# A change to a kernel

A Trainium2 kernel in raw Bass. Each change is traced through the code before it is run; then its result is given, and at the end why.

## The inputs

From the reference program:

~~~python
D_MODEL = 1024
BATCH = 1
SEQ = 256
DEPTH = 2
N_MIXERS = 2
N_HGRN_LAYERS = (DEPTH + 1) // 2
N_DSA_LAYERS = DEPTH // 2
HGRN_EXPAND = 128
HGRN_HEADS = D_MODEL // HGRN_EXPAND
HGRN_DK = HGRN_EXPAND
HGRN_DV = D_MODEL // HGRN_HEADS
HGRN_CHUNK = 32
ATT_HEADS = 16
ATT_HEAD_DIM = D_MODEL // ATT_HEADS
ATT_KV_HEADS = 2
ATT_GROUP = ATT_HEADS // ATT_KV_HEADS
IDX_HEADS = 8
IDX_HEAD_DIM = 64
TOPK_MAX = 256
Q_BLOCK = 128
DSA_SPLITS = (ATT_HEADS * ATT_HEAD_DIM, ATT_KV_HEADS * ATT_HEAD_DIM, ATT_KV_HEADS * ATT_HEAD_DIM,
              IDX_HEADS * IDX_HEAD_DIM, IDX_HEAD_DIM, IDX_HEADS)
DSA_IN_WIDTH = sum(DSA_SPLITS)
REL_BUCKETS = 32
REL_MAX_DIST = 128
D_FF = 2816
CONV_WIDTH = 3
EPS = 1e-6
NEG_BIG = -1e30
TINY = 1e-30
N_EVEN = (DEPTH + 1) // 2
N_ODD = DEPTH // 2
N_NORMS = 6
D_FF_2 = ((8 * D_MODEL // 3 + 127) // 128) * 128
FFN_RES = 0.5
SB_HEADS = 8
SB_HEAD_DIM = 64
SB_WIDTH = SB_HEADS * SB_HEAD_DIM
SB_BLOCK = 128
CONV_CH = D_MODEL // 2
def setup_inputs(seed=0):
    out = dict(first_inputs(seed))
    for name, value in second_inputs(seed + 1).items():
        if name != "x":
            out[name + "_2"] = value
    return out
def setup_inputs(seed=0):
    import zlib
    import numpy as np
    out = dict(_drawn_inputs(seed))
    spreads = {}
    factors = {'gla_b_gate_2': 8.0}
    for name, (base, spread) in spreads.items():
        noise = np.random.default_rng([zlib.crc32(name.encode()), seed]).standard_normal(out[name].shape)
        drawn = base * np.exp(spread * noise) if base else spread * noise
        out[name] = __import__('jax').numpy.asarray(drawn.astype(out[name].dtype))
    for name, factor in factors.items():
        out[name] = (out[name] * factor).astype(out[name].dtype)
    return out
~~~

## The kernel

This version passes the check below. Parts that the changes do not touch are left out, as marked.

~~~python
from contextlib import ExitStack
import math
import numpy as np
import concourse.bass as bass
from concourse import mybir
F32 = mybir.dt.float32
F32R = mybir.dt.float32r
BF16 = mybir.dt.bfloat16
U8 = mybir.dt.uint8
ALU = mybir.AluOpType
ACT = mybir.ActivationFunctionType
AX_X = mybir.AxisListType.X
P = 128
D = 1024
SEQ = 256
NTB = SEQ // P
NK = D // P
FF = 2816
SLAB = 256
NF = FF // SLAB
RING = 4
# ... lines 22 to 28 left out
ATT_HEADS = 16
IDX_HEADS = 8
# ... lines 31 to 47 left out
EACH = [slice(c, c + 1, 1) for c in range(NK)]
PAIRS = [slice(c, c + 2, 1) for c in range(0, NK, 2)]
HYB_QK = ((0, 0), (1, 2), (2, 1), (3, 3))
HYB_INPUT, HYB_GATE = 6 * SLAB, 8 * SLAB
# ... lines 52 to 58 stand in the diff
HALF_K = NK // 2
HGRN_PAIRS = ((0, 1), (2, 3), (0, 1), (2, 3))
GLA_PAIRS = ((3, 0), (1, 2), (3, 0))
NEXT_PIECES = (2, 2, 1, 2, 1)
HGRN_OUT, DSA_OUT, HYB_OUT, GLA_OUT = (2, 3, 0, 1), (0, 1, 2, 3), (0, 1, 2, 3), (1, 2, 3, 0)
FFN_SLOTS = [(2, 3, 0, 1), (0, 1, 2, 3), (2, 3, 0, 1), (0, 1, 2, 3), (2, 3, 0, 1), (1, 2, 3, 0)]
AT_BANKS, HEADS_BANK, TURNED_BANK = ((0, 1), (2, 3)), (0, 4), 6
IDENT, CAUSAL, STRICT, TRI, ONES, ONEHOT, ZEROS = 0, 128, 256, 384, 512, 640, 1024
# ... lines 67 to 93 left out
    def __call__(self, sem, more=1):
        self.n[sem] = self.n.get(sem, 0) + more
        return self.n[sem]
class Uses:
    def __init__(self):
        self.uses = [0] * RING
        self.dmas = [0] * RING
    def take(self, slot, dmas=1):
        u = self.uses[slot]
        self.uses[slot] += 1
        self.dmas[slot] += 16 * dmas
        return u, self.dmas[slot]
# ... lines 106 to 108 left out
def build(nc, A, out):
    with ExitStack() as ctx:
        def sb(name, shape, dt=F32):
            return ctx.enter_context(nc.sbuf_tensor(name, shape, dt))
        def sem(name):
            return ctx.enter_context(nc.semaphore(name))
        raw = [sb(f"raw{s}", [P, 2048]) for s in range(RING)]
        w_hi = [sb(f"w_hi{s}", [P, 2048], F32R) for s in range(RING)]
        w_lo = [sb(f"w_lo{s}", [P, 2048], F32R) for s in range(RING)]
# ... lines 118 to 128 left out
        ps = ctx.enter_context(nc.psum_tensor("ps", [P, 8, 512], F32))
        bias_dram = nc.dram_tensor("bias_rows", (ATT_HEADS, BIAS_ROWS, DISTS), F32, kind="Internal").ap()
        ident = const[:, IDENT:IDENT + P]
# ... lines 132 to 151 left out
        def words(a, n):
            return arena[:, a:a + n]
# ... lines 154 to 163 left out
        for name, src in [
            ("attn_norm", A["attn_norm"].rearrange("l (c p) -> (l c) p", p=P)),
            ("ffn_norm", A["ffn_norm"].rearrange("l (c p) -> (l c) p", p=P)),
            ("hgrn_gate_norm", A["hgrn_gate_norm"]),
            ("hgrn_lower_bounds", A["hgrn_lower_bounds"].rearrange("l (c p) -> (l c) p", p=P)),
            ("norm_g_2", A["norm_g_2"].rearrange("l g (c p) -> (l g c) p", p=P)),
# ... lines 170 to 196 left out
        hi_done = [sem(f"hi_done{s}") for s in range(RING)]
        slab_ready = [sem(f"slab_ready{s}") for s in range(RING)]
        slab_used = [sem(f"slab_used{s}") for s in range(RING)]
# ... lines 200 to 209 left out
        xn_ready, turned, x_hi_done, x_ready = sem("xn_ready"), sem("turned"), sem("x_hi_done"), sem("x_ready")
        proj_free = [sem(f"proj_free{s}") for s in range(RING)]
# ... lines 212 to 230 left out
        gate_rank, gate_mm, gate_x, gate_ln = sem("gate_rank"), sem("gate_mm"), sem("gate_x"), sem("gate_ln")
# ... lines 232 to 237 stand in the diff
            sem("sb_z"), sem("sb_min"), sem("sb_ln"), sem("sb_sp"), sem("sb_rest"), sem("sb_w"), sem("sb_pv"))
# ... lines 239 to 244 left out
        def col_slab(w, c0, n=SLAB):
            return w[:, bass.ds(c0, n)].rearrange("(c p) n -> p c n", p=P)
        def row_slab(w, r0):
            return w[bass.ds(r0, SLAB), :].rearrange("(c p) n -> p c n", p=P)
        def raw_cols(s, a=0, n=SLAB):
            return raw[s][:, :].rearrange("p (c n) -> p c n", c=NK)[:, :, a:a + n]
        def raw_rows(s):
            return raw[s][:, :].rearrange("p (c n) -> p c n", c=2)
        def wide_slab(w, c0, part):
# ... lines 254 to 259 stand in the diff
                    for g in range(2)]
# ... lines 261 to 263 left out
        FFNS = [ffn_w[0], ffn_w[1], ffn1_w[0], ffn2_w[0], ffn1_w[1], ffn2_w[1]]
        hgrn_in, hgrn_out = A["hgrn_w_in"][0], A["hgrn_w_out"][0]
# ... lines 266 to 272 stand in the diff
                k=words(8192, 2048), decay=words(10240, 2048), qt=words(12288, 2048), scores=words(14336, 2048),
                cross=words(2048, 1024), sq=[words(10240, 1024), words(11264, 1024)], near=words(11264, 1024))
        def gla_views():
            return dict(
                q=words(0, 1024), k=words(1024, 1024), v=proj[:, 4:8, :], gate=words(4096, 2048),
                x=words(6656, 1024), f=words(6656, 1024), decay=words(8704, 1024), e=words(9728, 1024),
                qt=words(10752, 1024), scores=words(12800, 1024), cross=words(13824, 512),
# ... lines 280 to 289 stand in the diff
                mask=words(6144, 512).rearrange("p (b s) -> p b s", b=2),
# ... lines 291 to 322 left out
        def turned_chunks(tb, g, base=4):
# ... lines 324 to 333 left out
        def _(sp):
            ring = Uses()
            def load(slot, pieces):
                u, _ = ring.take(slot, len(pieces))
                sp.wait_ge(slab_ready[slot], u + 1)
                for dst, src in pieces:
                    sp.dma_start(dst, src).then_inc(raw_full[slot], 16)
# ... lines 341 to 358 left out
            def load_out(w, slots, order):
                for s in order:
                    load(s, [(raw_rows(s), row_slab(w, slots.index(s) * SLAB))])
# ... lines 362 to 383 left out
            def load_ffn(f):
# ... lines 385 to 391 left out
                with sp.Fori(0, NF - 2) as i:
                    sp.wait_ge(slab_ready[c], i + (ring.uses[c] + 1))
                    sp.dma_start(raw_cols(c), col_slab(up, i * SLAB + 2 * SLAB)).then_inc(raw_full[c], 16)
                    sp.wait_ge(slab_ready[d], i + (ring.uses[d] + 1))
                    sp.dma_start(raw_cols(d), col_slab(up, i * SLAB + (FF + 2 * SLAB))).then_inc(raw_full[d], 16)
                    sp.wait_ge(slab_ready[a], i + (ring.uses[a] + 1))
# ... lines 398 to 405 left out
            for p0, t, k, src in row_src[1:]:
                sp.dma_start(rows[p0:p0 + k, t, :], src).then_inc(rows_in, 16)
# ... lines 408 to 412 left out
            load_four_columns(hgrn_in, 0, 1)
# ... lines 414 to 432 stand in the diff
            for c in range(CONV_CHUNKS):
                s = 2 + c % 2
                load(s, [(raw_cols(s, at, P), col_slab(hyb_in, col0 + c * P, P)) for at, col0 in ((0, HYB_INPUT), (P, HYB_GATE))])
            for s, col0 in HYB_QK:
                load(s, [(raw_cols(s), col_slab(hyb_in, col0 * SLAB))])
# ... lines 438 to 455 left out
        def _(pool):
            ring = Uses()
            def low(slot, u):
                pool.wait_ge(hi_done[slot], u + 1)
                pool.tensor_tensor(w_lo[slot][:, :], raw[slot][:, :], w_hi[slot][:, :].bitcast(F32), ALU.subtract)\
                    .then_inc(slab_ready[slot], 1)
            def low_one(slot):
                u, _ = ring.take(slot)
                low(slot, u)
# ... lines 465 to 470 left out
            def ffn_elsewhere(f):
# ... lines 472 to 474 left out
                ring.skip(c, NF - 1)
                ring.skip(d, NF - 1)
            pool.memset(eps_col, EPS).then_inc(eps_set, 1)
            pool.memset(zeros, 0.0).then_inc(zeros_set, 1)
            ring.skip(0, 4)
# ... lines 480 to 486 stand in the diff
            for tb in range(NTB):
# ... lines 488 to 490 left out
                for g in range(0, ATT_HEADS, 4):
                    S = (tb + 1) * P
# ... lines 493 to 499 stand in the diff
            for s in range(RING):
                ring.skip(s, 1)
            for s in (2, 3, 0, 1, 2, 3):
                low_one(s)
# ... lines 504 to 508 left out
            for j in range(POOL_TAPS):
                k = CONV_TAPS - POOL_TAPS + j
                src, w = hyb["pad"][:, c, k:k + SEQ], col("conv_dw_w_2", k * 4 + c)
                if j == 0:
                    pool.tensor_scalar(more, src, w, None, ALU.mult).then_inc(cv_more, 1)
                else:
                    if j > 1:
                        pool.wait_ge(cv_more, j)
                    pool.tensor_scalar(product, src, w, None, ALU.mult).then_inc(cv_product, 1)
# ... lines 518 to 524 left out
        def _(act):
            ring, want = Uses(), Tally()
            made = [0] * RING
            def link(ins):
                ins.then_inc(act_step, 1)
                act.wait_ge(act_step, want(act_step))
            def high(slot, u, full):
                act.wait_ge(raw_full[slot], full)
                act.wait_ge(slab_used[slot], u + 1)
                act.activation(w_hi[slot][:, :], raw[slot][:, :], ACT.Copy).then_inc(hi_done[slot], 1)
            def high_one(slot, dmas=1):
                high(slot, *ring.take(slot, dmas))
            def high_part(slot, part, cut=1024, dmas=1, first_done=None):
                if part == 0:
                    u, full = ring.take(slot, dmas)
                    act.wait_ge(raw_full[slot], full)
                    act.wait_ge(slab_used[slot], u + 1)
                at = slice(0, cut) if part == 0 else slice(cut, 2048)
                ins = act.activation(w_hi[slot][:, at], raw[slot][:, at], ACT.Copy)
                if part == 1:
                    ins.then_inc(hi_done[slot], 1)
# ... lines 546 to 553 left out
            def all_copied():
                for s in range(RING):
                    act.wait_ge(proj_free[s], made[s] + 1)
            def evacuate(s, dst, scale=1.0, func=ACT.Copy, bank=None):
                act.wait_ge(slab_used[s], ring.uses[s] + 1)
                ins = act.activation(dst, ps[:, 4 + s if bank is None else bank, :], func, scale=scale).then_inc(proj_free[s], 1)
                made[s] += 1
                return ins
            def evacuate_pair(pair, dst, func=ACT.Copy, banks=None):
                act.wait_ge(slab_used[pair[1]], ring.uses[pair[1]] + 1)
                for tb, s in enumerate(pair):
                    src = ps[:, 4 + s if banks is None else banks[tb], :].rearrange("p (j c) -> p j c", j=2)
                    act.activation(dst[:, :, tb * SLAB:tb * SLAB + SLAB], src, func).then_inc(proj_free[s], 1)
# ... lines 567 to 616 left out
            def ffn(conv, f_conv, f):
                a, b_, c_, d = FFN_SLOTS[f]
# ... lines 619 to 652 left out
                def first_taps(g, i):
                    for b in range(2):
# ... lines 655 to 657 left out
                        act.activation(ff_c[:, b, g, :], ff_u[:, b, g, :], ACT.Identity, bias=cols[:, bass.ds(cb, 1)],
                                       scale=cols[:, bass.ds(c, 1)]).then_inc(first_tap[g][b], 1)
# ... lines 660 to 717 left out
                ring.skip(a, NF - 1)
                ring.skip(c_, NF - 2)
                ring.skip(d, NF - 2)
                high_one(b_)
                if f < len(FFNS) - 1:
                    high_one(c_, NEXT_PIECES[f])
                if conv:
                    alone(NF - 1, True)
                else:
                    gates(NF - 1)
                    ups(NF - 1)
                    split(0, NF - 1, True)
                    split(1, NF - 1, True)
                if f < len(FFNS) - 1:
                    high_one(d, NEXT_PIECES[f])
                preload(ACT.Sqrt)
            act.dma_start(ident, A["shape_const"][:, IDENT:IDENT + P]).then_inc(first_in, 16)
            p0, t, k, src = row_src[0]
            act.dma_start(rows[p0:p0 + k, t, :], src).then_inc(first_in, 16)
# ... lines 737 to 740 left out
            def columns(a, z, times):
                act.wait_ge(rows_turned, times)
                act.activation(cols[:, a:z], ps[:, 0:2, :].rearrange("p b n -> p (b n)")[:, a:z], ACT.Copy).then_inc(cols_ready, 1)
# ... lines 744 to 794 left out
            def normed_ffn(f, norm, updates, conv=False, f_conv=0, after_out=True, last=None, half=False, gain=None, first=True):
                a, b_, c_, _ = FFN_SLOTS[f]
# ... lines 797 to 830 left out
            high_one(2)
# ... lines 832 to 840 stand in the diff
            q_words = words(0, 2048).rearrange("p (s n) -> p s n", s=RING)
# ... lines 842 to 845 left out
                index_relu(bank)
# ... lines 847 to 860 stand in the diff
            high_one(3)
            UNITS = NTB * ATT_HEADS
            def exps(n):
                S = (n // ATT_HEADS + 1) * P
                act.wait_ge(at_max, n + 1)
                logit = dsa["a"][n // 2 % 4][:, n % 2, 0:S]
                act.activation(logit, logit, ACT.Exp, scale=-1.0,
                               bias=dsa["att_min"][:, n:n + 1], accum_out=dsa["att_sum"][:, n:n + 1]).then_inc(at_exp, 1)
# ... lines 869 to 1022 left out
        def _(dve):
# ... lines 1024 to 1027 left out
            def link(ins):
                ins.then_inc(dve_step, 1)
                dve.wait_ge(dve_step, want(dve_step))
            def flat(bank, n=1):
                return ps[:, bank:bank + n, :].rearrange("p b n -> p (b n)")
            def copy_product(s, at, parts=(P, 512), scale=1.0, bank=None):
                used[s] += 1
                made[s] += 1
                dve.wait_ge(slab_used[s], used[s] + 1)
                dst, src = arena[0:parts[0], at:at + parts[1]], ps[0:parts[0], 4 + s if bank is None else bank, 0:parts[1]]
                dve.tensor_scalar(dst, src, scale, None, ALU.mult).then_inc(proj_free[s], 1)
# ... lines 1039 to 1075 left out
            def scaled_block(tb, between=lambda: None, eps_added=False):
                if not eps_added:
                    add_eps(tb, EPS)
                between()
                r = inverse_rms(tb)
                for half in range(2):
                    at = slice(half * 512, half * 512 + 512)
                    dve.tensor_scalar(xn[:, tb, at], h[:, tb, at], r, None, ALU.mult).then_inc(xn_ready, 1)
# ... lines 1084 to 1098 left out
            def gain_half(tb, last, eps, half):
# ... lines 1100 to 1106 left out
                dve.tensor_tensor(xn[:, tb, at], flat(2 * tb + half), gain_row[:, at], ALU.mult).then_inc(y_gained, 1)
# ... lines 1108 to 1128 left out
                final_half(tb, 0)
                final_half(tb, 1)
            def out_used():
                for s in range(RING):
                    used[s] += 1
            def low_one(slot):
                u, _ = lows.take(slot)
                dve.wait_ge(hi_done[slot], u + 1)
                dve.tensor_tensor(w_lo[slot][:, :], raw[slot][:, :], w_hi[slot][:, :].bitcast(F32), ALU.subtract)\
                    .then_inc(slab_ready[slot], 1)
            def low_part(slot, part):
                at = slice(0, 1280) if part == 0 else slice(1280, 2048)
                if part == 0:
                    u, _ = lows.take(slot)
                    dve.wait_ge(hi_done[slot], u + 1)
                ins = dve.tensor_tensor(w_lo[slot][:, at], raw[slot][:, at], w_hi[slot][:, at].bitcast(F32), ALU.subtract)
                if part == 1:
                    ins.then_inc(slab_ready[slot], 1)
            def low_piece(slot, piece):
                at = slice(piece * 512, piece * 512 + 512)
                if piece == 0:
                    u, _ = lows.take(slot)
                    dve.wait_ge(hi_done[slot], u + 1)
                ins = dve.tensor_tensor(w_lo[slot][:, at], raw[slot][:, at], w_hi[slot][:, at].bitcast(F32), ALU.subtract)
                if piece == 3:
                    ins.then_inc(slab_ready[slot], 1)
            def low_half(slot, part):
                at = slice(part * 1024, part * 1024 + 1024)
                if part == 0:
                    dve.wait_ge(gate_high, 1)
                else:
                    u, _ = lows.take(slot)
                    dve.wait_ge(hi_done[slot], u + 1)
# ... lines 1162 to 1166 left out
            def residual_ffn(f, norm, out_slots, normed=False, first=True):
# ... lines 1168 to 1190 left out
                scaled_block(1, eps_added=not first)
                split_normed(1, *norm)
            def after_ffn(f, norm, normed=False, early=None):
                last, d = FFN_SLOTS[f][1], FFN_SLOTS[f][3]
                if not normed:
                    add_block(0, last)
                    low_piece(d, 0)
                    scaled_block(0, lambda: low_piece(d, 1))
                    add_half(1, last, 0)
                    split_normed(0, *norm, {4: lambda: add_half(1, last, 1)})
                    scaled_block(1)
                    low_piece(d, 2)
                    split_normed(1, *norm)
                    low_piece(d, 3)
                else:
                    dve.wait_ge(gain_in, want(gain_in, 16))
                    gain_block(0, last, 4.0 * EPS)
                    add_normed_block(0)
                    scaled_block(0, lambda: low_part(d, 1))
# ... lines 1210 to 1218 left out
            def ffn(conv, f_conv, f):
                a, b_, c_, d = FFN_SLOTS[f]
# ... lines 1221 to 1224 left out
                def low(slot, u):
                    dve.wait_ge(hi_done[slot], u)
                    dve.tensor_tensor(w_lo[slot][:, :], raw[slot][:, :], w_hi[slot][:, :].bitcast(F32), ALU.subtract)\
                        .then_inc(slab_ready[slot], 1)
                def gated(i, b, up):
# ... lines 1230 to 1232 left out
                    dve.tensor_tensor(ff_g[:, b, :], ff_s[:, b, :], up, ALU.mult).then_inc(gt_done[b], 1)
# ... lines 1234 to 1324 left out
                lows.skip(c_, NF - 2)
                lows.skip(d, NF - 2)
                lows.skip(a, NF - 2)
                low_one(b_)
                if conv:
                    body(NF - 1, 0, 2, True)
                else:
                    last_body(NF - 1)
                if f < len(FFNS) - 1:
                    low_one(c_)
                    if f > 1:
                        low_part(d, 0)
                used[a] += NF
                used[b_] += 2
                used[c_] += NF - 1
# ... lines 1340 to 1344 left out
            def linear_attention(la, H, dv, groups, gains, value_lows, elsewhere, low_after, last_lows):
# ... lines 1346 to 1358 left out
                def masked(n, g):
# ... lines 1360 to 1364 left out
                    src = ps[:, 2 * (n % 2) + g, 0:H * 64].rearrange("p (b n m) -> p b n m", b=H, m=m)
# ... lines 1366 to 1491 left out
            for s in range(RING):
# ... lines 1493 to 1497 left out
                dve.wait_ge(proj_free[s], made[s] + 1)
# ... lines 1499 to 1509 left out
            ffn(True, 0, 0)
# ... lines 1511 to 1535 stand in the diff
                for hd in range(IDX_HEADS):
                    w = dsa["w_scaled"][:, tb * IDX_HEADS + hd:tb * IDX_HEADS + hd + 1]
                    bank, at = (2 * (1 + hd // 4) + hd % 2, hd // 2 % 2) if tb else (hd % 2, hd // 2)
                    dve.wait_ge(ix_relu, bank + 1)
                    r = dsa["relu"][:, bank, at * S:at * S + S]
                    if hd == 0:
                        dve.tensor_scalar(score, r, w, None, ALU.mult).then_inc(ix_acc, 1)
                    else:
                        dve.wait_ge(ix_acc, tb * IDX_HEADS + hd)
                        dve.scalar_tensor_tensor(score, r, w, score, ALU.mult, ALU.add).then_inc(ix_acc, 1)
            low_one(0)
            dve.wait_ge(ix_acc, NTB * IDX_HEADS)
            for tb in range(NTB):
                S = (tb + 1) * P
# ... lines 1550 to 1552 left out
                rest, src = dsa["rest"][:, 0:S], score
                for _ in range(TOP_K // 8):
                    link(dve.max(top8, src))
                    link(dve.match_replace(rest, top8, src, TAKEN))
                    src = rest
# ... lines 1558 to 1560 left out
                dve.tensor_tensor(diag, diag, const[:, CAUSAL:CAUSAL + P], ALU.subtract).then_inc(at_mask, 1)
            UNITS = NTB * ATT_HEADS
            def logits(n):
                tb, hd = divmod(n, ATT_HEADS)
                S = (tb + 1) * P
# ... lines 1566 to 1575 left out
            def copy_turned(pair):
                S = (pair // (ATT_HEADS // 2) + 1) * P
# ... lines 1578 to 1771 left out
        def _(pe):
            used, made, want = [0] * RING, [0] * RING, Tally()
            def three(out_ap, a, b, start, stop):
                (a_hi, a_lo), (b_hi, b_lo) = a, b
                pe.matmul(out_ap, a_hi, b_hi, start=start, stop=False, skip_group_check=True)
                pe.matmul(out_ap, a_hi, b_lo, start=False, stop=False, skip_group_check=True)
                return pe.matmul(out_ap, a_lo, b_hi, start=False, stop=stop, skip_group_check=True)
            def with_high(out_ap, a_hi, b, start):
                b_hi, b_lo = b
                pe.matmul(out_ap, a_hi, b_hi, start=start, stop=False, skip_group_check=True)
                pe.matmul(out_ap, a_hi, b_lo, start=False, stop=False, skip_group_check=True)
            def with_low(out_ap, a_lo, b_hi, stop):
                return pe.matmul(out_ap, a_lo, b_hi, start=False, stop=stop, skip_group_check=True)
            def weights(s, a, n):
                return w_hi[s][:, a:a + n], w_lo[s][:, a:a + n]
            def acts(k, a=0, n=SEQ):
                return x_hi[:, k, a:a + n], x_lo[:, k, a:a + n]
            def features(s, bank, a, n, at, fresh=None, halves_at=None):
                out_ap = ps[0:n, bank, at:at + SEQ]
                for k0 in range(0, NK, 2):
                    if halves_at is not None and k0 == HALF_K:
                        pe.wait_ge(slab_ready[s], halves_at)
                    if fresh is None:
                        for k in (k0, k0 + 1):
                            ins = three(out_ap, weights(s, k * SLAB + a, n), acts(k), k == 0, k == NK - 1)
                        continue
                    if bank >= 4:
                        pe.wait_ge(x_ready, fresh + 2 * (bank - 4) + 2)
                    for k in (k0, k0 + 1):
                        pe.wait_ge(x_hi_done, fresh + k + 1)
                        for j, w in enumerate(weights(s, k * SLAB + a, n)):
                            pe.matmul(out_ap, w, x_hi[:, k, :], start=k == 0 and j == 0, stop=False, skip_group_check=True)
                    for k in (k0, k0 + 1):
                        pe.wait_ge(x_ready, fresh + k + 1)
# ... lines 1806 to 1822 stand in the diff
            def project_four(how, n, fresh=None):
                with pe.Fori(0, n) as i:
                    for s in range(RING):
                        pe.wait_ge(slab_ready[s], i + (used[s] + 2))
                        pe.wait_ge(proj_free[s], i + (made[s] + 1))
                        (how(s) if s or fresh is None else how(s, fresh)).then_inc(slab_used[s], 1)
# ... lines 1829 to 1831 left out
            def begin(s):
                pe.wait_ge(slab_ready[s], used[s] + 2)
                pe.wait_ge(proj_free[s], made[s] + 1)
                used[s] += 1
                made[s] += 1
# ... lines 1837 to 1848 stand in the diff
                        k = part * HALF_K + kk
# ... lines 1850 to 1864 stand in the diff
                    if part == 0:
                        for q in pair:
# ... lines 1867 to 1873 stand in the diff
                for s in range(RING):
                    pe.wait_ge(proj_free[s], made[s] + 1)
            def x_new(n=NK):
                return want(x_ready, n) - n
            def x_split(n=NK):
                pe.wait_ge(x_ready, want(x_ready, n))
# ... lines 1880 to 1883 left out
            def turn_block(tb, base=4):
                for c in range(NK):
                    if c % 4 == 0:
                        pe.wait_ge(xn_ready, want(xn_ready))
                    at = tb * SEQ + c % 2 * P
                    ins = pe.transpose(ps[:, base + c // 2, at:at + P], xn[:, tb, c * P:c * P + P], ident)
                    if c % 2 == 1:
                        ins.then_inc(turned, 1)
            def project_block(slots, need, tb, ks, at={}, begin=0, end=NK - 1):
                for k in ks:
                    s, kk = slots[k // 2], k % 2
# ... lines 1895 to 1898 left out
                    banks = [ps[:, 2 * tb + half, :] for half in range(2)]
# ... lines 1900 to 1931 left out
            def ffn(f, late=False, before_end=lambda: None):
                a, b_, c_, d = FFN_SLOTS[f]
                q0, s0, conv = f * NF, sums_before(f), f < 2
                x0, x1 = x_new(), x_new()
# ... lines 1936 to 2157 left out
            pe.wait_ge(proj_free[0], made[0] + 1)
# ... lines 2159 to 2164 left out
            project_four(feature_slab, 1)
            la = hgrn_views()
            linear_attention(la, HG_HEADS, P, [(pair, part, tb) for pair in HGRN_PAIRS for part in range(2) for tb in range(NTB)], 2,
                             (2,) * len(LEVELS))
# ... lines 2169 to 2183 stand in the diff
                per = 512 // S
                if pair == 2:
                    pe.wait_ge(ix_relu, 2)
                for i in range(per):
                    for odd in range(2):
                        hd = (max(pair - 1, 0) * per + i) * 2 + odd
                        ins = pe.matmul(ps[:, 2 * pair % 4 + odd, i * S:i * S + S],
                                        dsa["qi"][odd * 64:odd * 64 + 64, hd // 2, tb * P:tb * P + P],
                                        dsa["ki"][odd * 64:odd * 64 + 64, 0:S], start=True, stop=True, skip_group_check=True)
# ... lines 2193 to 2195 left out
            begin(0)
# ... lines 2197 to 2209 stand in the diff
            PAIRS_IN_BLOCK = ATT_HEADS // 2
            def queries_keys(pair):
                tb, c = divmod(pair, PAIRS_IN_BLOCK)
                S = (tb + 1) * P
# ... lines 2214 to 2216 left out
                if c == 2 * (RING - 1):
                    pe.wait_ge(proj_free[0], made[0] + 1)
# ... lines 2219 to 2225 stand in the diff
            def turn_probs(pair):
                tb = pair // PAIRS_IN_BLOCK
# ... lines 2228 to 2235 left out
            def values(pair):
                tb, c = divmod(pair, PAIRS_IN_BLOCK)
                if pair == 0:
                    pe.wait_ge(proj_free[0], made[0] + 1)
                pe.wait_ge(at_pt, pair + 1)
                kv = c // (PAIRS_IN_BLOCK // 2) * 64
# ... lines 2242 to 2287 left out
            for l in range(2):
                turn_block(0)
                if l == 0:
                    hyb = hyb_views()
                    x0, x1 = x_new(), x_new()
# ... lines 2293 to 2449 left out
~~~

## The check

Each version is built for the chip and then run in the instruction-level simulator with its race detector on. The run must end, and the outputs must be finite and agree with the reference within bounds. A version can fail by a data race, a semaphore race, a deadlock, NaN or inf, wrong values, a read of memory that it has not written, or a refusal by the build. The simulator fills memory that was never written with NaN and refuses most reads of bytes that still belong to an earlier tile.

## Change 1, to the kernel above

~~~diff
--- before.py
+++ after.py
@@ -52,7 +52,8 @@
 GATE_BANK, INPUT_BANK = (2, 4, 2, 4), (3, 6, 3, 6)
 GLA_REST = (0, 1, 2, 3)
 FIRST_BANK = 2
-DSA_QUERIES, DSA_KEYS = ((0, 0), (1, 1), (3, 2), (0, 3)), 2
+DSA_QUERIES = ((0, 0), (1, 1), (3, 2), (0, 3))
+KEY_COLS, KEYS_BANK = 256 + 64 + IDX_HEADS, (2, 3)
 CROSS_BANK = {HG_HEADS: 4, GLA_HEADS: 5}
 WIDE = 2 * SLAB
 SECOND = 1
@@ -232,6 +233,7 @@
         gate_log, gate_decay = sem("gate_log"), sem("gate_decay")
         ix_dots, ix_relu, ix_acc = sem("ix_dots"), sem("ix_relu"), sem("ix_acc")
         la_products, la_diagonal = sem("la_products"), sem("la_diagonal")
+        keys_turned, keys_in = sem("keys_turned"), sem("keys_in")
         at_mask, at_bias, at_qk, at_max, at_exp, at_tr, at_pt, at_pv = (
             sem("at_mask"), sem("at_bias"), sem("at_qk"), sem("at_max"), sem("at_exp"), sem("at_tr"), sem("at_pt"), sem("at_pv"))
         sb_z, sb_min, sb_ln, sb_sp, sb_rest, sb_w, sb_pv = (
@@ -254,6 +256,8 @@
             return w[part * 512:part * 512 + 512, bass.ds(c0, WIDE)].rearrange("(c p) n -> p c n", p=P)
         def raw_wide(s):
             return raw[s][:, :].rearrange("p (c n) -> p c n", c=HALF_K)
+        def raw_keys(s):
+            return raw[s][:, 0:HALF_K * KEY_COLS].rearrange("p (c n) -> p c n", c=HALF_K)
         def gate_up_pieces(up, part, s):
             rows_, to = up[part * 512:part * 512 + 512, :], raw_wide(s)
             return [(to[:, :, g * SLAB:g * SLAB + SLAB], rows_[:, g * FF:g * FF + SLAB].rearrange("(c p) n -> p c n", p=P))
@@ -266,7 +270,7 @@
         dsa_in, dsa_out = A["dsa_w_in"][0], A["dsa_w_out"][0]
         hyb_in, hyb_out = A["hyb_w_in_2"][0], A["hyb_w_out_2"][0]
         gla_in, gla_out = A["gla_w_in_2"][0], A["gla_w_out_2"][0]
-        DSA_K, DSA_V, DSA_QI, DSA_KI, DSA_W = 1024, 1152, 1280, 1792, 1856
+        DSA_K, DSA_QI, DSA_KI = 1024, 1280, 1792
         def hgrn_views():
             return dict(
                 q=words(0, 2048), f=words(2048, 2048), v=proj[:, 8:12, :], gate=words(6144, 2048),
@@ -280,10 +284,11 @@
                 sq=[words(6656, 1024), words(7680, 1024)], near=words(9728, 512), rank=proj[0:GATE_RANK, 12, 0:SEQ])
         def dsa_views():
             return dict(
-                q=words(0, 2048).rearrange("p (c t) -> p c t", t=SEQ), k=words(14336, 1024).rearrange("p (g j t) -> p g j t", g=2, t=SEQ),
+                q=words(0, 2048).rearrange("p (c t) -> p c t", t=SEQ), k=words(3840, 512).rearrange("p (g t) -> p g t", t=SEQ),
+                kv=words(2048, 512).rearrange("p (b n) -> p b n", b=NTB), kw=words(4352, 144).rearrange("p (b n) -> p b n", b=NTB),
                 qi=words(2560, 1024).rearrange("p (c t) -> p c t", t=SEQ), ki=words(3584, SEQ),
-                v=words(3584 + SEQ, SEQ).rearrange("p (b n) -> p b n", b=NTB), w=words(4096, 16),
-                w_scaled=words(4112, 16), att_min=words(4128, 32), att_sum=words(4160, 32), att_inv=words(4192, 32),
+                v=words(2048, 512).rearrange("p (b n) -> p b n", b=NTB)[:, :, P:2 * P],
+                w_scaled=words(4496, 16), att_min=words(4512, 32), att_sum=words(4544, 32), att_inv=words(4576, 32),
                 relu=words(12288, 6 * 512).rearrange("p (b s) -> p b s", b=6),
                 bias_0=words(12288, ATT_HEADS * P).rearrange("p (h c) -> p h c", h=ATT_HEADS),
                 score=words(5120, 512).rearrange("p (b s) -> p b s", b=2), rest=words(5632, SEQ),
@@ -414,19 +419,15 @@
             load_four_wide(hgrn_in, 2 * D, 2)
             load_out(hgrn_out, HGRN_OUT, range(RING))
             load_ffn_and_bias(0)
-            ki = dsa_in[:, DSA_KI:DSA_KI + 64].rearrange("(c p) n -> p c n", p=P)
-            load(0, [(raw_cols(0, 0, IDX_HEADS), col_slab(dsa_in, DSA_W, IDX_HEADS)),
-                     (raw_cols(0, IDX_HEADS, P), col_slab(dsa_in, DSA_V, P))])
-            load(1, [(raw_cols(1, 0, 64), ki), (raw_cols(1, 64, 64), ki)])
+            for part in range(2):
+                rows_ = dsa_in[part * 512:part * 512 + 512, :]
+                load(part, [(raw_keys(part)[:, :, at:at + n], rows_[:, col0:col0 + n].rearrange("(c p) n -> p c n", p=P))
+                            for at, col0, n in ((0, DSA_K, 256), (256, DSA_KI, 64 + IDX_HEADS))])
             load(2, [(raw_cols(2), col_slab(dsa_in, DSA_QI))])
             load(3, [(raw_cols(3), col_slab(dsa_in, DSA_QI + SLAB))])
-            k0, k1 = (dsa_in[:, DSA_K + 64 * j:DSA_K + 64 * j + 64].rearrange("(c p) n -> p c n", p=P) for j in range(2))
-            for s, part in DSA_QUERIES[:2]:
+            for s, part in DSA_QUERIES:
                 load(s, [(raw_cols(s), col_slab(dsa_in, part * SLAB))])
-            load(DSA_KEYS, [(raw_cols(DSA_KEYS, 64 * j, 64), k) for j, k in enumerate([k0, k0, k1, k1])])
-            for s, part in DSA_QUERIES[2:]:
-                load(s, [(raw_cols(s), col_slab(dsa_in, part * SLAB))])
-            load_out(dsa_out, DSA_OUT, DSA_OUT[1:] + DSA_OUT[:1])
+            load_out(dsa_out, DSA_OUT, (2, 1, 3, 0))
             load_ffn(1)
             load_ffn(2)
             load_wide_pair(hyb_in, 4 * SLAB, (0, 1))
@@ -480,7 +481,7 @@
             for s in range(1, RING):
                 ring.skip(s, 5)
             ffn_elsewhere(0)
-            for s, n in enumerate((3, 2, 2, 2)):
+            for s, n in enumerate((3, 2, 1, 2)):
                 ring.skip(s, n)
             pool.wait_ge(bias_in, 16 * (P // BIAS_ROWS))
             dsa = dsa_views()
@@ -493,7 +494,7 @@
                     dst = bias_x[:, g:g + 4, :] if tb else dsa["bias_0"][:, g:g + 4, :]
                     pool.tensor_tensor(dst, bias_x[:, g:g + 4, SEQ - S:SEQ],
                                        dsa["mask"][:, tb, 0:S].unsqueeze(1).broadcast_to([P, 4, S]), ALU.add).then_inc(at_bias, 1)
-            for s in (1, 2, 3, 0):
+            for s in (2, 1, 3, 0):
                 low_one(s)
             ffn_elsewhere(1)
             ffn_elsewhere(2)
@@ -832,9 +833,14 @@
             high_one(3)
             for s in range(RING):
                 made[s] += 1
-            for s in range(RING):
-                high_one(s, 4 if s == DSA_KEYS else 1)
             dsa = dsa_views()
+            high_one(0)
+            high_one(1)
+            act.wait_ge(keys_turned, 1)
+            act.activation(dsa["ki"], ps[:, KEYS_BANK[1], 0:SEQ], ACT.Copy).then_inc(keys_in, 1)
+            act.activation(dsa["k"].rearrange("p g t -> p (g t)"), ps[:, KEYS_BANK[0], :], ACT.Copy, scale=-64 ** -0.5)\
+                .then_inc(keys_in, 1)
+            high_one(3)
             def index_relu(bank):
                 act.wait_ge(ix_dots, bank + 1)
                 act.activation(dsa["relu"][:, bank, :], ps[:, bank % 4, :], ACT.Relu).then_inc(ix_relu, 1)
@@ -847,14 +853,6 @@
             high_one(0)
             evacuate(1, q_words[:, 1, :])
             high_one(1)
-            act.wait_ge(ix_acc, NTB * IDX_HEADS)
-            act.wait_ge(slab_used[DSA_KEYS], ring.uses[DSA_KEYS] + 1)
-            for j in range(2):
-                half = slice(64 * j, 64 * j + 64)
-                ins = act.activation(dsa["k"][half, :, j, :], ps[half, 4 + DSA_KEYS, :].rearrange("p (g t) -> p g t", t=SEQ),
-                                     ACT.Copy, scale=-64 ** -0.5)
-            ins.then_inc(proj_free[DSA_KEYS], 1)
-            made[DSA_KEYS] += 1
             high_one(2)
             evacuate(3, q_words[:, 2, :])
             preload(ACT.Exp)
@@ -1511,25 +1509,23 @@
             after_ffn(0, ("attn_norm", 1))
             low_one(2)
             dsa = dsa_views()
-            used[0] += 1
-            made[0] += 1
-            dve.wait_ge(slab_used[0], used[0] + 1)
-            weights_values = ps[:, 0, 0:NTB * (IDX_HEADS + P)].rearrange("p (b n) -> p b n", b=NTB)
-            dve.tensor_copy(dsa["w"].rearrange("p (b n) -> p b n", b=NTB), weights_values[:, :, 0:IDX_HEADS])
-            dve.tensor_copy(dsa["v"], weights_values[:, :, IDX_HEADS:IDX_HEADS + P]).then_inc(proj_free[0], 1)
+            for s in range(2):
+                used[s] += 1
+                made[s] += 1
+            dve.wait_ge(slab_used[1], used[1] + 1)
+            dve.tensor_copy(dsa["kv"], ps[:, 0:NTB, 0:SLAB]).then_inc(proj_free[0], 1)
+            dve.tensor_copy(dsa["kw"], ps[:, 0:NTB, SLAB:KEY_COLS]).then_inc(proj_free[1], 1)
             low_one(3)
-            copy_product(1, 3584, (P, SEQ), bank=1)
             low_one(0)
             low_one(1)
             copy_product(2, 2560)
-            low_one(2)
             copy_product(3, 3072)
             low_one(3)
             all_copied()
-            for s in (0, 1, 2, 3, 0):
+            for s in (0, 1, 3, 0):
                 used[s] += 1
                 made[s] += 1
-            link(dve.tensor_scalar(dsa["w_scaled"], dsa["w"], IDX_HEADS ** -0.5 * 64 ** -0.5, None, ALU.mult))
+            link(dve.tensor_scalar(dsa["w_scaled"].rearrange("p (b n) -> p b n", b=NTB), dsa["kw"][:, :, 64:64 + IDX_HEADS], IDX_HEADS ** -0.5 * 64 ** -0.5, None, ALU.mult))
             for tb in range(NTB):
                 S = (tb + 1) * P
                 score = dsa["score"][:, tb, 0:S]
@@ -1806,17 +1802,6 @@
                         ins = pe.matmul(out_ap, weights(s, k * SLAB + a, n)[0], x_lo[:, k, :], start=False, stop=k == NK - 1,
                                         skip_group_check=True)
                 return ins
-            def tokens(s, bank, a, n, at, blocks, fresh):
-                for tb in blocks:
-                    out_ap = ps[:, bank, at + tb * n:at + tb * n + n]
-                    for k0 in range(0, NK, 2):
-                        for k in (k0, k0 + 1):
-                            pe.wait_ge(x_hi_done, fresh + k + 1)
-                            with_high(out_ap, acts(k, tb * P, P)[0], weights(s, k * SLAB + a, n), k == 0)
-                        for k in (k0, k0 + 1):
-                            pe.wait_ge(x_ready, fresh + k + 1)
-                            ins = with_low(out_ap, acts(k, tb * P, P)[1], weights(s, k * SLAB + a, n)[0], k == NK - 1)
-                return ins
             def feature_slab(s, fresh=None):
                 features(s, 4 + s, 0, P, 0, fresh)
                 return features(s, 4 + s, P, P, SEQ)
@@ -1837,12 +1822,12 @@
             def project(how, s):
                 begin(s)
                 how(s).then_inc(slab_used[s], 1)
-            def tokens_wide(s, bank, tb, part, fresh=None, turn_at=None):
-                out_ap = ps[:, bank, :]
+            def tokens_wide(s, bank, tb, part, fresh=None, turn_at=None, wide=WIDE):
+                out_ap = ps[:, bank, 0:wide]
                 if fresh is None:
                     for kk in range(HALF_K):
                         k = part * HALF_K + kk
-                        ins = three(out_ap, acts(k, tb * P, P), weights(s, kk * WIDE, WIDE), k == 0, k == NK - 1)
+                        ins = three(out_ap, acts(k, tb * P, P), weights(s, kk * wide, wide), k == 0, k == NK - 1)
                     return ins
                 for k0 in range(0, HALF_K, 2):
                     for kk in (k0, k0 + 1):
@@ -1850,15 +1835,15 @@
                         pe.wait_ge(x_hi_done, fresh + k + 1)
                         if k == turn_at:
                             turn_block(1)
-                        with_high(out_ap, acts(k, tb * P, P)[0], weights(s, kk * WIDE, WIDE), k == 0)
+                        with_high(out_ap, acts(k, tb * P, P)[0], weights(s, kk * wide, wide), k == 0)
                         if k == NK - 1 and turn_at == NK:
                             turn_block(1)
                     for kk in (k0, k0 + 1):
                         k = part * HALF_K + kk
                         pe.wait_ge(x_ready, fresh + k + 1)
-                        ins = with_low(out_ap, acts(k, tb * P, P)[1], weights(s, kk * WIDE, WIDE)[0], k == NK - 1)
+                        ins = with_low(out_ap, acts(k, tb * P, P)[1], weights(s, kk * wide, wide)[0], k == NK - 1)
                 return ins
-            def token_part(pair, part, tb, fresh=None, banks=None, turn_at=None):
+            def token_part(pair, part, tb, fresh=None, banks=None, turn_at=None, wide=WIDE):
                 s = pair[part]
                 if tb == 0:
                     pe.wait_ge(slab_ready[s], used[s] + 2)
@@ -1867,7 +1852,7 @@
                             pe.wait_ge(proj_free[q], made[q] + 1)
                     used[s] += 1
                     made[s] += 1
-                ins = tokens_wide(s, 4 + pair[tb] if banks is None else banks[tb], tb, part, fresh, turn_at)
+                ins = tokens_wide(s, 4 + pair[tb] if banks is None else banks[tb], tb, part, fresh, turn_at, wide)
                 if tb == NTB - 1:
                     ins.then_inc(slab_used[s], 1)
             def all_copied():
@@ -2169,15 +2154,23 @@
             project_out_turned(HGRN_OUT, PAIRS, 7)
             ffn(0, False, lambda: turn_block(0))
             x0, x1 = x_new(), x_new()
-            begin(0)
-            tokens(0, 0, 0, IDX_HEADS + P, 0, [0], x0)
-            turn_block(1)
-            tokens(0, 0, 0, IDX_HEADS + P, 0, [1], x1).then_inc(slab_used[0], 1)
-            begin(1)
-            features(1, 1, 0, P, 0).then_inc(slab_used[1], 1)
-            for s in (2, 3):
-                project(feature_slab, s)
+            for part in range(2):
+                token_part((0, 1), part, 0, x0, (0, 1), NK, KEY_COLS)
+            for part in range(2):
+                token_part((0, 1), part, 1, x1, (0, 1), None, KEY_COLS)
+            project(feature_slab, 2)
             dsa = dsa_views()
+            def turn_keys(bank, at, src):
+                return pe.transpose(ps[:, bank, at:at + P], src.unsqueeze(1).broadcast_to([P, 2, 64]), ident)
+            for s in range(2):
+                pe.wait_ge(proj_free[s], made[s] + 1)
+            for tb in range(NTB):
+                turn_keys(KEYS_BANK[1], tb * P, dsa["kw"][:, tb, 0:64])
+            for g in range(2):
+                for tb in range(NTB):
+                    ins = turn_keys(KEYS_BANK[0], g * SEQ + tb * P, dsa["kv"][:, tb, g * 64:g * 64 + 64])
+            ins.then_inc(keys_turned, 1)
+            project(feature_slab, 3)
             def index_dots(pair):
                 tb = min(pair, 1)
                 S = (tb + 1) * P
@@ -2197,13 +2190,14 @@
             features(0, 4, 0, P, 0)
             for s in range(RING):
                 pe.wait_ge(proj_free[s], copied[s] + 1)
+            pe.wait_ge(keys_in, 2)
             index_dots(0)
             index_dots(1)
             features(0, 4, P, P, SEQ).then_inc(slab_used[0], 1)
             index_dots(2)
-            for s in (1, 2, 3):
+            for s in (1, 3):
                 project(feature_slab, s)
-            for s in (0, DSA_KEYS):
+            for s in range(2):
                 pe.wait_ge(proj_free[s], made[s] + 1)
             pe.wait_ge(ix_relu, 6)
             UNITS = NTB * ATT_HEADS
@@ -2219,7 +2213,7 @@
                 for j in range(2):
                     rows_of = slice(64 * j, 64 * j + 64)
                     ins = pe.matmul(ps[:, AT_BANKS[group % 2][j], at:at + S], dsa["q"][rows_of, c, tb * P:tb * P + P],
-                                    dsa["k"][rows_of, c // (PAIRS_IN_BLOCK // 2), j, 0:S], start=True, stop=True,
+                                    dsa["k"][rows_of, c // (PAIRS_IN_BLOCK // 2), 0:S], start=True, stop=True,
                                     skip_group_check=True)
                 if pair % 2 == 1:
                     ins.then_inc(at_qk, 1)
~~~

### Trace

1. Hunks in order.
- Constants: `DSA_KEYS` is dropped. `KEY_COLS` = 256+64+8 = 328 and `KEYS_BANK` = (2, 3) are added.
- Semaphores `keys_turned` and `keys_in` are added.
- `raw_keys(s)` views raw columns 0:1312 as 4 x 328.
- The DSA offsets lose V and W.
- `dsa_views`: `k` moves to 3840, `kv` is at 2048, `kw` at 4352, and `v` is a view of `kv`. The small tables move to 4496..4608.
- sp: slots 0 and 1 now carry half-K slabs. The key slab in slot 2 is gone, and the out order is (2, 1, 3, 0).
- pool: skip counts become (3, 2, 1, 2), and the low order is 2, 1, 3, 0.
- act: highs for 0 and 1, then a wait on `keys_turned`, two copies out of banks 3 and 2, then high 3. The old key evacuation goes.
- dve: `kv` and `kw` copies from banks 0 and 1. `copy_product(1, ...)` and `low_one(2)` go.
- pe: `tokens` is removed, and `tokens_wide` and `token_part` gain `wide`. Projection goes by parts over slots 0 and 1, then come the key transposes. `index_dots` waits on `keys_in`, and the query-key matmul loses index j.

2. Columns. K is 1024..1151 and V is 1152..1279, so 256 columns from 1024 give both. KI is 1792..1855 and W is 1856..1863, so 72 columns from 1792 give both. In each 328-wide row, 0:128 is K, 128:256 V, 256:320 ki and 320:328 w. The matmul reads `weights(s, kk * wide, wide)`, with starts 0, 328, 656, 984 and last end 1312, the same as `raw_keys`. The output is 328 fp32 of a 512 bank, which is legal.

3. DMA counts. Each part issues two pieces, 32 increments. The highs for c_ = 0 and d = 1 in `ffn` use `NEXT_PIECES[0]` = 2 for both slots. Equal, so `raw_full` agrees.

4. Arena. q is 0..2048, kv 2048..2560, qi 2560..3584, ki 3584..3840, k 3840..4352, kw 4352..4496, w_scaled ..4512, min ..4544, sum ..4576 and inv ..4608. Score begins at 5120. There is no overlap. `kw` has 2 x 72 words, and the source `SLAB:KEY_COLS` is 72 wide. `v` is `kv[:, :, 128:256]`, which is V.

5. Slot tallies. Loads before the out slabs: slot 0 carries keys, q0 and q3 (3), slot 1 keys and q1 (2), slot 2 QI (1), slot 3 QI and q2 (2). The pool skips (3, 2, 1, 2) match. On dve, used gains 0 and 1, then 2 and 3 through `copy_product`, then (0, 1, 3, 0), the same totals. On act, the removed high of slot 2 is the removed key slab. These close.

6. Order of the first projection on pe. Does each slab it waits for become ready before something it holds back? The printed sequence is:
`ffn(0, False, lambda: turn_block(0))`
`token_part((0, 1), part, 0, x0, (0, 1), NK, KEY_COLS)` for part 0, then part 1.
With tb == 0, `token_part` runs `pe.wait_ge(slab_ready[s], used[s] + 2)` with s = pair[part]. Part 0 waits for slot 0. Its k runs over 0..3, so `k == NK - 1 and turn_at == NK` never holds and no `turn_block(1)` is issued. Part 1 first waits for slot 1. Only afterwards, at k = 7 inside `tokens_wide`, does it call `turn_block(1)`. Block 1 is thus transposed strictly after slot 1's new slab is ready.

7. Who makes slot 1 ready? Pool skips slot 1 (`ring.skip(s, 5)`, `ffn_elsewhere(0)`, then 2 more), so the low half is on dve. The end of `ffn` on dve does `low_one(c_)`, slot 0, and only `if f > 1` does it do `low_part(d, 0)`. With f = 0, d = `FFN_SLOTS[0][3]` = 1 is left to `after_ffn(0, ("attn_norm", 1))`. There `normed` is False, so the printed branch runs: `low_piece(d, 0)`, `scaled_block(0, lambda: low_piece(d, 1))`, `add_half`, `split_normed(0, ...)`, `scaled_block(1)`, `low_piece(d, 2)`, `split_normed(1, *norm)`, `low_piece(d, 3)`. The increment is `if piece == 3: ins.then_inc(slab_ready[slot], 1)`. Slot 1's `slab_ready` therefore rises only after `split_normed(1, ...)`.

8. Could the threshold be met by an older increment? `load` waits `slab_ready[slot] >= u + 1` before reusing a slot, so use u leaves u + 2. pe's `used[s] + 2` with used = u is exactly the increment of the current slab. The older value is one short.

9. What does `split_normed(1)` need? Its body is left out. Its role is fixed by its neighbours: `scaled_block(1)` writes `xn[:, 1, ...]` and raises `xn_ready`, pe's `turn_block(1)` turns that into banks 4..7 columns 256..511 and raises `turned`, and the x_hi/x_lo halves with `x_ready` for block 1 come from those turned columns. The pe side uses them as `x1`. Block 1's split cannot proceed before `turn_block(1)` unless it read untransposed data.

10. Cycle: pe waits at `slab_ready[1]` in part 1. dve holds that increment behind `split_normed(1)`, whose input is `turn_block(1)`. pe issues that only after the wait. In the earlier version `turn_block(1)` came between the two `tokens` calls of slot 0, before `begin(1)`, so the slot 1 wait followed the transpose. No other printed instruction raises `slab_ready[1]` or turns block 1: dve's `low_one(1)` comes after `after_ffn`, and pool's `low_one(1)` belongs to the out slab.

11. Can act break the cycle? It can supply `hi_done[1]`, from `high_one(d, NEXT_PIECES[f])`, but that only lets pieces 0..2 run. It does not raise `slab_ready[1]`.

12. Remaining places. The turned keys go into banks 2 and 3, after pe waits `proj_free` of slots 0 and 1, which dve raises after `after_ffn`'s reads of those ffn banks. `turn_keys` reads [128, 2, 64], so rows 0..63 and 64..127 hold the same key, as the j-free matmul wants. K is scaled by -64 ** -0.5 as before. `index_dots` waits `keys_in` 2 before overwriting banks 0..3 and reading ki. Nothing fails here, and nothing here is reached.

13. Weighing. The layout, counts and banks close. The one fault is the order at slot 1: pe needs slab 1 before turning block 1, dve needs block 1 turned before finishing slab 1. It holds on every schedule, since both engines' programs are fixed in order. The forecast is a deadlock in the DSA projection after the first feed-forward. The remaining doubt is the unseen body of `split_normed`.

Verdict before the run: it deadlocks (chance of passing: 4 in 100).

### Result

The version was refused by the build.

~~~text
AssertionError: matmul: the stationary operand (lhsT) lowers to [[16384, 128], [0, 2], [1, 64]], which must be a [K, M] pattern with exactly one free dimension (got 3 dims including the partition dim); slice or rearrange lhsT so its free dims merge (the compiler back end: "RHS AP can only have one free dimension")
  line 2441, in kernel: build(nc, A, out)
  line 1767, in build: @block.tensor
  line 2168, in _: turn_keys(KEYS_BANK[1], tb * P, dsa["kw"][:, tb, 0:64])
  line 2164, in turn_keys: return pe.transpose(ps[:, bank, at:at + P], src.unsqueeze(1).broadcast_to([P, 2, 64]), ident)
~~~

## Trying a fix

The message refuses the lhsT of the `turn_keys` call on `dsa["kw"][:, tb, 0:64]`. Its pattern is 128 partitions, then [0, 2] and [1, 64]: two free dimensions, since step 0 cannot merge with step 1. Change 1 set this off with `src.unsqueeze(1).broadcast_to([P, 2, 64])`, which both calls of the helper use, so the `kv` keys would be refused too. The repair must still put each key on partitions 0..63 and 64..127 of its bank. Two plain 64-column transposes do that without more arena. Steps 6, 7 and 10 also hold a separate fault: `slab_ready[1]` comes from `low_piece(d, 3)` behind `split_normed(1, *norm)`, which likely needs `turn_block(1)`, issued only after that wait. The piece has to come before the split.

~~~diff
--- before.py
+++ after.py
@@ -1199,6 +1199,6 @@
                     scaled_block(1)
                     low_piece(d, 2)
+                    low_piece(d, 3)
                     split_normed(1, *norm)
-                    low_piece(d, 3)
                 else:
                     dve.wait_ge(gain_in, want(gain_in, 16))
@@ -2162,5 +2162,7 @@
             dsa = dsa_views()
             def turn_keys(bank, at, src):
-                return pe.transpose(ps[:, bank, at:at + P], src.unsqueeze(1).broadcast_to([P, 2, 64]), ident)
+                for j in range(2):
+                    ins = pe.transpose(ps[64 * j:64 * j + 64, bank, at:at + P], src, ident)
+                return ins
             for s in range(2):
                 pe.wait_ge(proj_free[s], made[s] + 1)
~~~

Each stationary operand becomes [128, 64] with one free dimension, and the two outputs together fill the 128 partitions that the copies read. The last transpose still carries `keys_turned`. Slab 1 now becomes ready without block 1 being turned, so the cycle opens; the piece needs only `hi_done[1]`, already awaited by piece 0. The risks are the output start at partition 64, a left-out count in the projection, or a hidden wait. A pass is more likely than not. Chance of passing: 74 in 100.

The patched version was refused by the build.

~~~text
DOES NOT COMPILE: (Matmult: I-7078)Source Kernel "kernel:"File "kernel.py",line 2165 [INTERNAL_ERROR] [NCC_IBIR151] PSUM partition on transpose matrix multiplication outputs must be 0, got partition 64 instead!
[cut]
~~~

### A second try, on top of the first

The first fault is gone: the lhsT pattern is accepted. The first patch fell short, because it brought in the new refusal. The message says that the outputs of a transpose matrix multiplication must start at PSUM partition 0 and that this one starts at 64, which is the j = 1 output `ps[64 * j:64 * j + 64, bank, at:at + P]` of `pe.transpose` in `turn_keys`; the rest of the message is cut. The rule names transposes only. A plain matmul computes lhsT.T @ rhs, so with `src` as [128 tokens, 64] and `ident` as the moving operand it yields the same [64, 128] values, and its output may start at partition 64, which selects the column tile. Both halves use it, so both hold equally computed keys. The order of `low_piece` stays as patched; no run has reached it yet.

~~~diff
--- before.py
+++ after.py
@@ -2163,5 +2163,6 @@
             def turn_keys(bank, at, src):
                 for j in range(2):
-                    ins = pe.transpose(ps[64 * j:64 * j + 64, bank, at:at + P], src, ident)
+                    ins = pe.matmul(ps[64 * j:64 * j + 64, bank, at:at + P], src, ident, start=True, stop=True,
+                                    skip_group_check=True)
                 return ins
             for s in range(2):
~~~

A plain fp32 product with the identity leaves each key as one term plus zeros, and every token of `kv` and `kw` is written and should be finite. Each matmul starts and stops its own group on its own columns, so cleared bits harm nothing. The last one still raises `keys_turned`. The remaining risk is what no run has reached: the slab 1 order, left-out counts and rounding of near-tied index scores. A pass is likely. Chance of passing: 77 in 100.

The patched version passed the check.

The pass confirms that plain products with `ident` build with outputs starting at partition 64, and that the counts close; the patched version was not run on a chip. The stationary operand is cured. The `low_piece(d, 3)` move rests on the left-out body of `split_normed`; no run tested it alone, so the deadlock is not proven. It gives up that piece's place after `split_normed(1, *norm)`, and `turn_keys` issues 12 products instead of 6.

## Why change 1 failed

The rule that decides the case comes from the first message: outside DoubleRow, a stationary operand has exactly one free dimension once its free dims merge. An outer free dimension of count above 1 merges with a contiguous inner one only if its step equals the inner run, here 64, and a repeat has step 0.

The second message gives the rule that the first patch broke: the output of a transpose matrix multiplication starts at PSUM partition 0. A plain matmul was accepted at partition 64.

The kernel before the change had its doubled keys from duplicate slab loads, so it gave the PE no repeated pattern for them and turned no keys.

On a chip. The build refuses this version, so no program exists and nothing reaches a chip.

The trace in hindsight. Step 12 went wrong. It states "`turn_keys` reads [128, 2, 64], so rows 0..63 and 64..127 hold the same key" and "Nothing fails here". It checked what the transpose would produce and assumed that the operand was legal, while the transpose in `turn_block` takes the plain slice `xn[:, tb, c * P:c * P + P]`. Step 13's "The one fault is the order at slot 1" repeats the error, since a refusal while the kernel is built comes before any wait runs.

The cycle of steps 6 to 11 was not run, and its claim to hold on every schedule rests on an inferred `split_normed`. It is likely sound: `token_part` waits for slot 1 before `turn_block(1)`, and `low_piece(d, 3)` follows `split_normed(1, *norm)`. The patched version does not have that order, because `low_piece(d, 3)` now stands ahead of `split_normed(1, *norm)`.

To carry over. When a change feeds a broadcast or reshaped view to `pe.transpose` or as a matmul's stationary operand, write out its step and count pairs and check that the free dimensions merge into one; a step of 0 beside a contiguous run does not. Check also that a transpose's output starts at PSUM partition 0.
